# A change to a kernel

A Trainium2 kernel in raw Bass. Each change is traced through the code before it is run; then its result is given, and at the end why.

## The inputs

From the reference program:

~~~python
D_MODEL = 1024
BATCH = 1
SEQ = 256
DEPTH = 2
GRID_W = 64
CTX_LEN = 256
N_MIXERS = 2
N_ATTN_LAYERS = (DEPTH + 1) // 2
N_LRU_LAYERS = DEPTH // 2
HEAD_DIM = 64
N_HEADS = 16
N_KV_HEADS = 4
GROUP = N_HEADS // N_KV_HEADS
WINDOW = 128
ATTN_BLOCK = 128
ROPE_THETA = 10000.0
D_RNN = 1280
LRU_BLOCKS = 16
LRU_BLOCK_W = D_RNN // LRU_BLOCKS
CONV_W = 4
CONV_LEFT = 2
LRU_C = 8.0
N_EXPERTS = 64
TOP_K = 8
N_GROUPS = 8
TOPK_GROUPS = 4
D_EXPERT = 256
ROUTED_SCALE = 2.5
MOE_BLOCK = 128
RMS_EPS = 1e-6
kernel_name = 'hybrid_swa_sink_rglru_moe_dit'
~~~

The reference program's inputs, by name, type and shape:

~~~text
x: float32 [1, 256, 1024]
c: float32 [1, 1024]
ctx: float32 [1, 256, 1024]
c_ctx: float32 [1024]
ada_w: float32 [2, 1024, 6144]
ada_b: float32 [2, 6144]
norm1_g: float32 [2, 1024]
norm2_g: float32 [2, 1024]
attn_w_qkv: float32 [1, 1024, 1536]
attn_w_o: float32 [1, 1024, 1024]
attn_sink: float32 [1, 16]
lru_w_in: float32 [1, 1024, 2560]
lru_conv_w: float32 [1, 4, 1280]
lru_conv_b: float32 [1, 1280]
lru_wa: float32 [1, 2, 16, 80, 80]
lru_ba: float32 [1, 2, 1280]
lru_wx: float32 [1, 2, 16, 80, 80]
lru_bx: float32 [1, 2, 1280]
lru_lam: float32 [1, 2, 1280]
lru_w_out: float32 [1, 1280, 1024]
moe_router_w: float32 [2, 1024, 64]
moe_router_bias: float32 [2, 64]
moe_w_gate: float32 [2, 64, 1024, 256]
moe_w_up: float32 [2, 64, 1024, 256]
moe_w_down: float32 [2, 64, 256, 1024]
shared_w_gate: float32 [2, 1024, 256]
shared_w_up: float32 [2, 1024, 256]
shared_w_down: float32 [2, 256, 1024]
final_g: float32 [1024]
~~~

## The kernel

This version passes the check below. Parts that the changes do not touch are left out, as marked.

~~~python
import math
import concourse.bass as bass
from concourse import mybir
from contextlib import ExitStack
F32 = mybir.dt.float32
BF16 = mybir.dt.bfloat16
F32R = mybir.dt.float32r
I32 = mybir.dt.int32
U32 = mybir.dt.uint32
ALU = mybir.AluOpType
ACT = mybir.ActivationFunctionType
AX = mybir.AxisListType
P = 128
D = 1024
KD = D // P
SEQ = 256
CTX = 256
TOK = SEQ + CTX
LAT_TILES = SEQ // P
TILES = TOK // P
NMOD = 6
SH1, SC1, GATE1, SH2, SC2, GATE2 = range(NMOD)
# ... lines 23 to 26 left out
KV = 4
GROUP = HEADS // KV
HD = 64
QD = HEADS * HD
# ... lines 31 to 33 left out
SCALE = HD ** -0.5
NEG = -1e30
RNN = 1280
RB = 16
RW = RNN // RB
NB = RNN // P
HT = P // 2
def gate_tiles():
    tiles = []
    for j in range(RNN // HT):
        first, last = HT * j // RW * RW, (HT * j + HT - 1) // RW * RW + RW - 1
        tiles += [(j, k) for k in range(first // P, last // P + 1)]
    return tiles
GATE_TILES = gate_tiles()
# ... lines 48 to 73 left out
FIELD = {}
# ... lines 75 to 80 left out
    def __init__(self, eng, sem):
        self.eng, self.sem, self.n = eng, sem, 0
# ... lines 83 to 88 left out
class Core:
    def __init__(self, nc, stack, ins, table, out):
        self.nc, self.stack, self.ins, self.out = nc, stack, ins, out
        self.table_dram = table
        self.mod_rows = nc.dram_tensor("mod_rows", (2, 2, NMOD * D), F32, kind="Internal").ap()
        self.h2_rows = nc.dram_tensor("h2_rows", (TOK, D), F32, kind="Internal").ap()
        self.y_rows = nc.dram_tensor("y_rows", (TOK * TOPK, D), F32, kind="Internal").ap()
        self.mod_layer = 0
        self.sems = []
    def sem(self, name):
        self.sems.append(self.nc.alloc_semaphore(name=name))
        return self.sems[-1]
# ... lines 101 to 106 left out
    def mod_slots(self, first, n):
        return self.mods[:, first:first + n, :] if first < 8 else self.mods_rest[:, first - 8:first - 8 + n, :]
    def mod(self, t, m):
        return self.mod_slots(MOD_SLOT[self.mod_layer][t // LAT_TILES][m], 1)[:, 0, :]
    def mod_source(self, layer, stream, a, b):
        rows = self.mod_rows[layer, stream, a * D:b * D]
        return rows.partition_broadcast(P).rearrange("p (m d) -> p m d", d=D)
# ... lines 114 to 116 left out
class AdaGroups:
    W = 2 * D
    TILES = 4
    def __init__(self, g, tag, groups, bank, w, row, gains):
        self.g, self.groups, self.bank, self.bufs = g, groups, bank, len(w)
        self.count = len(groups) * KD
        self.w, self.row, self.gains = w, row, gains
        bufs = self.bufs
        self.w_in = [g.sem(f"{tag}_w_in{i}") for i in range(bufs)]
        self.small, self.used, self.added = g.sem(tag + "_small"), g.sem(tag + "_used"), g.sem(tag + "_added")
        self.ready, self.stored = g.sem(tag + "_ready"), g.sem(tag + "_stored")
    def scaled(self, n):
        part = self.groups[n][1]
# ... lines 130 to 132 left out
    def load_small(self, q):
        ins = self.g.ins
        for n, (layer, part) in enumerate(self.groups):
            for j in range(self.TILES):
                c0 = part * self.W + j * 512
# ... lines 138 to 143 left out
    def load(self, q, m):
        n, k = divmod(m, KD)
        layer, part = self.groups[n]
        if m >= self.bufs:
            q.wait_ge(self.used, m - self.bufs + 1)
        src = self.g.ins["ada_w"][layer].rearrange("(p k) n -> p k n", k=KD)[:, k, part * self.W:(part + 1) * self.W]
        q.dma_start(self.w[m % self.bufs], src).then_inc(self.w_in[m % self.bufs], 16)
    def project(self, pe, m):
        n, k = divmod(m, KD)
        if k == 0 and n:
            pe.wait_ge(self.added, n)
        pe.wait_ge(self.w_in[m % self.bufs], 16 * (m // self.bufs + 1))
        for j in range(self.TILES):
            last = pe.matmul(self.g.ps[32 * j:32 * j + 32, self.bank, :], self.g.cs[:, k, :], self.w[m % self.bufs][:, j * 512:(j + 1) * 512],
                             start=(k == 0), stop=(k == KD - 1))
        last.then_inc(self.used, 1)
    def finish(self, dve, n):
        dve.wait_ge(self.small, 16 * self.smalls())
        dve.wait_ge(self.used, KD * (n + 1))
        dve.tensor_tensor(self.row[:, n, :], self.g.ps[:, self.bank, :], self.row[:, n, :], ALU.add).then_inc(self.added, 1)
        dve.wait_ge(self.added, n + 1)
        if self.scaled(n):
            r = self.scaled(n)[0]
            dve.scalar_tensor_tensor(self.row[r, n, :], self.row[r, n, :], 1.0, self.gains[r, :], ALU.add, ALU.mult).then_inc(self.ready, 1)
        else:
            dve.sem_inc(self.ready, 1)
    def store(self, q, n):
        layer, part = self.groups[n]
        q.wait_ge(self.ready, n + 1)
        for s in range(2):
            for j in range(self.TILES):
                c0 = part * self.W + j * 512
                q.dma_start(self.g.mod_rows[layer, s:s + 1, c0:c0 + 512], self.row[32 * j + s:32 * j + s + 1, n, :]).then_inc(self.stored, 16)
    def wait_stored(self, q, n):
        q.wait_ge(self.stored, 16 * 2 * self.TILES * (n + 1))
def ada_phase(g):
    nc, ins = g.nc, g.ins
    with ExitStack() as st:
        sb = lambda n, s, d=F32: st.enter_context(nc.sbuf_tensor(n, s, d))
# ... lines 183 to 186 left out
        mod_in, x_in, consts = g.sem("mod_in0"), g.sem("x_in"), g.sem("consts")
        norm = NormRows(g, "n1", lambda t: g.mod(t, SH1), lambda t: g.mod(t, SC1))
        with nc.Block() as block:
            @block.sync
            def _(sp):
# ... lines 192 to 197 left out
                for stream in range(2):
                    sp.dma_start(g.mod_slots(2 * stream, 2), g.mod_source(0, stream, SH1, SC1 + 1)).then_inc(mod_in, 16)
# ... lines 200 to 206 left out
            def _(act):
# ... lines 208 to 213 left out
                for t in range(TILES):
                    norm.act(act, t)
            @block.tensor
            def _(pe):
                pe.wait_ge(c_silu, 2)
                for m in range(ada.count):
                    ada.project(pe, m)
            @block.vector
            def _(dve):
# ... lines 223 to 227 left out
                dve.tensor_copy(g.ident_bf[:], g.ident)
                dve.tensor_copy(g.mask_bf[:], g.field("mask"))
                dve.tensor_copy(g.before_bf[:], g.field("before"))
                ada.finish(dve, 0)
# ... lines 232 to 238 stand in the diff
        self.g, self.shift, self.gain = g, shift, gain
        self.squared, self.rooted = g.sem(tag + "_squared"), g.sem(tag + "_rooted")
        self.steps, self.ready = g.sem(tag + "_steps"), g.sem(tag + "_ready")
    def act(self, act, t):
        g = self.g
        act.activation(g.junk[:], g.x[:, t, :], ACT.Square, accum_out=g.sumsq[:, t:t + 1]).then_inc(self.squared, 1)
        act.wait_ge(self.squared, t + 1)
        act.activation(g.root[:, t:t + 1], g.sumsq[:, t:t + 1], ACT.Sqrt, bias=g.eps[:, 0:1], scale=1.0 / D).then_inc(self.rooted, 1)
    def dve(self, dve, t):
        g, h = self.g, self.g.h[:, t, :]
# ... lines 249 to 254 stand in the diff
            return
        rows.then_inc(self.steps, 1)
        dve.wait_ge(self.steps, 2 * t + 2)
        dve.tensor_tensor(h, h, self.shift(t), ALU.add).then_inc(self.ready, 1)
def qkv_phase(g, qT, kT, v):
    nc, ins = g.nc, g.ins
    PAIRS = HEADS // 2
    CH = 256
    NCH = QKV // CH
    HALF_Q = QD // 2
    with ExitStack() as st:
        sb = lambda n, s, d=F32: st.enter_context(nc.sbuf_tensor(n, s, d))
        h_hi = sb("n1_h_hi", [P, KD, TOK], F32R)
        h_lo = sb("n1_h_lo", [P, KD, TOK], F32R)
        w_hi = sb("qkv_w_hi", [P, 2, KD, CH], F32R)
        w_lo = sb("qkv_w_lo", [P, 2, KD, CH], F32R)
        w = qT[:].rearrange("p m c -> p (m c)").rearrange("p (q k c) -> p q k c", q=2, c=CH)
        qk = sb("qk", [P, TILES, QD + KVD])
        rot = g.h[:, 0, 0:CH]
        wide = lambda a: a.rearrange("p m d -> p (m d)")
        ada = AdaGroups(g, "ada1", [(0, 1), (0, 2)], 5, [wide(g.mods[:, 0:2, :]), wide(g.mods[:, 2:4, :]), wide(g.h[:, 2:4, :])],
                        g.h[:, 1, :].rearrange("p (n c) -> p n c", c=512), g.h[:, 0, 512:1024])
        g.mod_in = g.sem("mod_in1")
        w_ready = [g.sem(f"qkv_w_ready{q}") for q in range(2)]
# ... lines 279 to 281 left out
        hturned, h_high, h_split, hi_s, lo_s = (g.sem("qkv_" + n) for n in ("hturned", "h_high", "h_split", "hi_s", "lo_s"))
        projected, chain_s, kz = g.sem("qkv_projected"), g.sem("qkv_chain"), g.sem("k_zeroed")
        evac_a, evac_v = g.sem("qkv_evac_act"), g.sem("qkv_evac_dve")
        turned, turned_a, turned_v = g.sem("qk_turned"), g.sem("qk_turned_act"), g.sem("qk_turned_dve")
        jobs = [(c, t) for c in range(NCH) for t in range(TILES)]
        BANKS = 3
# ... lines 288 to 292 left out
        chunks = [("q", m) for m in range(PAIRS)] + [("k", m) for m in range(KV // 2)]
        def evacuated(eng, n):
            eng.wait_ge(evac_v if on_dve(n) else evac_a, count(n, on_dve(n)))
        with nc.Block() as block:
            @block.sync
            def _(sp):
                src = ins["attn_w_qkv"][0].rearrange("(p k) n -> p k n", k=KD)
                for n, (c, k0, k1) in enumerate(parts):
                    if c >= 2:
                        sp.wait_ge(lo_s, part_of(c - 2) + 1 if c > 2 else WPARTS)
                    done = w_first[n] if c == 0 else w_ready[c % 2]
                    if c < NCH - 2:
                        half, a = divmod(c, 2)
                        for s in range(2):
                            c0 = half * HALF_Q + s * (HALF_Q // 2) + a * (CH // 2)
                            sp.dma_start(w[:, c % 2, k0:k1, s * (CH // 2):(s + 1) * (CH // 2)],
                                         src[:, k0:k1, c0:c0 + CH // 2]).then_inc(done, 16)
                    else:
                        sp.dma_start(w[:, c % 2, k0:k1, :], src[:, k0:k1, c * CH:(c + 1) * CH]).then_inc(done, 16)
# ... lines 312 to 322 left out
            def _(act):
                def rows_high(t):
                    act.wait_ge(hturned, t + 1)
                    for b in range(2):
                        act.activation(h_hi[:, 4 * b:4 * b + 4, t * P:(t + 1) * P],
                                       g.ps[:, b, :].rearrange("p (k c) -> p k c", c=P), ACT.Copy).then_inc(h_high, 1)
                def weights_high(n):
                    c, k0, k1 = parts[n]
                    if c == 0:
                        act.wait_ge(w_first[n], 32)
                    else:
                        act.wait_ge(w_ready[c % 2], chunk_loaded(c))
                    if c >= 2:
                        act.wait_ge(projected, TILES * (c - 1))
                    act.activation(w_hi[:, c % 2, k0:k1, :], w[:, c % 2, k0:k1, :], ACT.Copy).then_inc(hi_s, 1)
# ... lines 338 to 344 left out
                for n, (c, t) in enumerate(jobs):
                    if not on_dve(n):
                        act.wait_ge(projected, n + 1)
                        dst = v[:, t, :] if c == NCH - 1 else qk[:, t, c * CH:(c + 1) * CH]
# ... lines 349 to 356 left out
            def _(dve):
                chain = Chain(dve, chain_s)
                def rows_low(t):
                    for b in range(2):
                        dve.wait_ge(h_high, 2 * t + b + 1)
                        part = (slice(None), slice(4 * b, 4 * b + 4), slice(t * P, (t + 1) * P))
                        dve.tensor_tensor(h_lo[part], g.ps[:, b, :].rearrange("p (k c) -> p k c", c=P),
                                          h_hi[part].bitcast(F32), ALU.subtract).then_inc(h_split, 1)
                def weights_low(n):
                    c, k0, k1 = parts[n]
                    dve.wait_ge(hi_s, n + 1)
                    dve.tensor_tensor(w_lo[:, c % 2, k0:k1, :], w[:, c % 2, k0:k1, :],
                                      w_hi[:, c % 2, k0:k1, :].bitcast(F32), ALU.subtract).then_inc(lo_s, 1)
# ... lines 370 to 379 left out
                for n, (c, t) in enumerate(jobs):
# ... lines 381 to 385 left out
                    c0, s0 = (FIELD[f][0] + t * HD for f in ("rope_c", "rope_s"))
# ... lines 387 to 416 left out
            def _(pe):
# ... lines 418 to 447 left out
                for m, (kind, i) in enumerate(chunks):
                    if m >= 2:
                        pe.wait_ge(turned_a if m % 2 else turned_v, m // 2)
                    for t in range(TILES):
                        src = qk[:, t, (QD if kind == "k" else 0) + i * P:(QD if kind == "k" else 0) + (i + 1) * P]
                        last = pe.transpose(g.ps[:, 6 + m % 2, t * P:(t + 1) * P], src, g.ident)
                    last.then_inc(turned, 1)
def attention_phase(g, qT, kT, v, o):
    nc, ins = g.nc, g.ins
# ... lines 457 to 461 left out
    with ExitStack() as st:
        sb = lambda n, s, d=F32: st.enter_context(nc.sbuf_tensor(n, s, d))
# ... lines 464 to 472 left out
        turned, evac_a, evac_v, mixed = g.sem("prob_turned"), g.sem("probT_act"), g.sem("probT_dve"), g.sem("mixed")
        chain_s, o_evac, sink_arg, sink_exp = g.sem("att_chain"), g.sem("o_evac"), g.sem("sink_arg"), g.sem("sink_exp")
        HALF = HEADS // 2
        with nc.Block() as block:
# ... lines 477 to 522 left out
            def _(dve):
# ... lines 524 to 538 left out
                def copy(w):
                    dve.wait_ge(turned, w + 1)
# ... lines 541 to 543 left out
                    dve.tensor_copy(probT[:, w % 2, k0:TOK], g.ps[:, T_BANK + w % 2, k0:TOK]).then_inc(evac_v, 1)
# ... lines 545 to 558 left out
            def _(act):
                def copy(w):
                    act.wait_ge(turned, w + 1)
# ... lines 562 to 564 left out
                    act.activation(probT[:, w % 2, k0:TOK], g.ps[:, T_BANK + w % 2, k0:TOK], ACT.Copy).then_inc(evac_a, 1)
                def sink_terms(n):
                    t, hs = n // 2, slice(n % 2 * HALF, (n % 2 + 1) * HALF)
                    act.wait_ge(sink_arg, n + 1)
                    act.activation(sinkexp[:, t, hs], sinkexp[:, t, hs], ACT.Exp).then_inc(sink_exp, 1)
                for u in range(len(units) + AHEAD):
                    if u < len(units):
# ... lines 572 to 575 left out
                        if u >= S_BANKS:
                            act.wait_ge(turned, u - S_BANKS + 1)
                        act.activation(prob[:, u % S_BANKS, k0:TOK], g.ps[:, u % S_BANKS, k0:TOK], ACT.Exp,
                                       bias=nbias[:, t, hd:hd + 1], scale=SCALE, accum_out=rowsum[:, t, hd:hd + 1]).then_inc(exped, 1)
# ... lines 580 to 584 left out
def project_phase(g, tag, w_dram, kp, nk, tiles, srcT=None, src=None, spare=None):
    rows = kp if srcT is None else srcT.shape[0]
    nc = g.nc
    with ExitStack() as st:
        sb = lambda n, s, d=F32: st.enter_context(nc.sbuf_tensor(n, s, d))
        w = sb(tag + "_w", [rows, nk, D])
        if srcT is None:
# ... lines 592 to 598 stand in the diff
        hturned, hT_done = g.sem(tag + "_hturned"), g.sem(tag + "_hT_done")
        g.h_stored, g.h_stores = h_stored, tiles
        norm = NormRows(g, tag + "_n2", lambda t: g.mod(t, SH2), lambda t: g.mod(t, SC2))
        turned_a, turned_v = g.sem(tag + "_turned_act"), g.sem(tag + "_turned_dve")
        gated_s, added = g.sem(tag + "_gated_s"), g.sem(tag + "_added")
# ... lines 604 to 610 left out
        with nc.Block() as block:
# ... lines 612 to 615 left out
            def _(pool):
                if rows > kp:
                    pad(pool, 1)
                if ada:
                    ada.load_small(pool)
                    for m in range(ada.count):
                        ada.load(pool, m)
# ... lines 623 to 625 left out
            def _(sp):
                for i in range(nk // WG):
                    if rows > kp:
                        sp.wait_ge(padded[i % 2], i // 2 + 1)
                    sp.dma_start(w[0:kp, WG * i:WG * (i + 1), :], w_dram[:, WG * i:WG * (i + 1), :]).then_inc(w_ready[i], 16)
                for t in range(tiles):
                    sp.wait_ge(norm.ready, t + 1)
                    sp.dma_start(g.h2_rows[t * P:(t + 1) * P, :], g.h[:, t, :]).then_inc(h_stored, 16)
            @block.tensor
            def _(pe):
                def turn_rows(t):
                    pe.wait_ge(norm.ready, t + 1)
# ... lines 638 to 641 left out
                    last.then_inc(hturned, 1)
                if src is not None:
                    for t in range(tiles):
# ... lines 645 to 649 left out
                        last.then_inc(turned, 1)
                for t in range(tiles):
# ... lines 652 to 656 left out
                    for k in range(nk):
                        if t == 0 and k % WG == 0:
                            pe.wait_ge(w_ready[k // WG], 16)
# ... lines 660 to 717 left out
class Routes:
    def __init__(self, sb, layer, tiles):
        n = f"l{layer}_"
        self.slot = sb(n + "slot", [P, tiles, EXPERTS])
        self.entry = sb(n + "entry", [P, tiles, EXPERTS, 3 * PIECES], BF16)
        self.expert = sb(n + "expert", [1, NBMAX], I32)
        self.count = sb(n + "count", [1, 1], I32)
class UnitRoutes:
    def __init__(self, sb, tiles):
        self.slot = sb("l0_slot", [P, tiles, EXPERTS])
        self.entry = sb("l0_entry", [P, tiles, EXPERTS, 3 * PIECES], BF16)
        self.owner = sb("l0_owner", [1, 2, NU], I32)
        self.count = sb("l0_count", [1, 1], I32)
class UnitWeights:
    def __init__(self, g, sb, routes):
        self.routes = routes
        self.wgu = sb("m0_wgu", [P, 2, 2, 2, KD, FE])
        self.wd = g.mods[:].rearrange("p m d -> p (m d)").rearrange("p (q s j d) -> p q s j d", q=2, s=2, d=D)
        self.gate_in, self.up_in, self.down_in = ([g.sem(f"m0_{n}_in{i}") for i in range(3)] for n in ("gate", "up", "down"))
        self.gate_w, self.up_w = (g.ins[n][0].rearrange("e (p k) f -> e p k f", k=KD) for n in ("moe_w_gate", "moe_w_up"))
        self.down_w = g.ins["moe_w_down"][0].rearrange("e (p j) d -> e p j d", j=KF)
# ... lines 739 to 760 left out
    def __init__(self, g, sb, layer):
        ins, tag = g.ins, f"m{layer}_"
        self.wgu = sb(tag + "wgu", [P, 2, 2, 2, KD, FE])
        self.wd = sb(tag + "wd", [P, 2, KF, D])
        self.gate_in, self.up_in = ([g.sem(f"{tag}{n}_in{q}") for q in range(2)] for n in ("gate", "up"))
        self.down_in = g.sem(f"{tag}down_in")
        self.gate_w, self.up_w = (ins[n][layer].rearrange("e (p k) f -> e p k f", k=KD) for n in ("moe_w_gate", "moe_w_up"))
        self.down_w = ins["moe_w_down"][layer].rearrange("e (p j) d -> e p j d", j=KF)
# ... lines 769 to 784 left out
    nc, ins = g.nc, g.ins
    tag = f"r{layer}"
    E, S = EXPERTS, slots_of(tiles)
    full = tiles * P // S
    with ExitStack() as st:
        sb = lambda n, s, d=F32: st.enter_context(nc.sbuf_tensor(f"{tag}_{n}", s, d))
        sem = lambda n: g.sem(f"{tag}_{n}")
# ... lines 792 to 822 left out
        turned, hidT_s, y_done, gated_s = sem("hid_turned"), sem("hidT_s"), sem("y_done"), sem("gated_s")
# ... lines 824 to 918 left out
                tok0 = g.field("tok")[:, 0:1, None].to_broadcast([P, tiles, E])
# ... lines 920 to 1001 left out
    nc, ins = g.nc, g.ins
    layer, tag = 0, "r0"
# ... lines 1004 to 1007 left out
        sb = lambda n, s, d=F32: st.enter_context(nc.sbuf_tensor(f"{tag}_{n}", s, d))
        sem = lambda n: g.sem(f"{tag}_{n}")
# ... lines 1010 to 1048 left out
        turned, hidT_s, y_done, gated_s = sem("hid_turned"), sem("hidT_s"), sem("y_done"), sem("gated_s")
# ... lines 1050 to 1154 left out
                tok0 = g.field("tok")[:, 0:1, None].to_broadcast([P, tiles, E])
# ... lines 1156 to 1160 left out
                dve.tensor_scalar(number[:], g.field("tok", E)[:, 0:1], 1.0, None, ALU.add).then_inc(number_s, 1)
# ... lines 1162 to 1285 left out
def unit_phase(g, tiles, routes, weights):
# ... lines 1287 to 1290 left out
    with ExitStack() as st:
        sb = lambda n, s, d=F32: st.enter_context(nc.sbuf_tensor(f"{tag}_{n}", s, d))
        sem = lambda n: g.sem(f"{tag}_{n}")
# ... lines 1294 to 1303 left out
        zeroed, issue = sem("zeroed"), sem("issue")
# ... lines 1305 to 1309 left out
        GU, YB, XB, HT, MB = 0, 1, 3, 5, 6
# ... lines 1311 to 1417 left out
                def project(bufs, a, loaded, count, done):
                    pe.wait_ge(loaded, count)
                    pe.sem_inc(issue, 1)
                    for k in range(KD):
                        for s in range(2):
                            last = pe.matmul(g.ps[half[s], GU, a * FE:(a + 1) * FE], xT[:, k, half[s]], wgu[:, bufs[s][0], bufs[s][1], a, k, :],
                                             start=(k == 0), stop=(k == KD - 1))
                    last.then_inc(done, 1)
# ... lines 1426 to 1521 left out
def expert_pair_phase(g, layer, tiles, routes, weights, total):
    nc = g.nc
    tag = f"m{layer}"
    S = slots_of(tiles)
    last_token = tiles * P - 1
    half = (slice(0, S), slice(S, 2 * S))
    with ExitStack() as st:
        sb = lambda n, s, d=F32: st.enter_context(nc.sbuf_tensor(f"{tag}_{n}", s, d))
        sem = lambda n: g.sem(f"{tag}_{n}")
# ... lines 1531 to 1544 left out
        gathered, zeroed, issue = sem("gathered"), sem("zeroed"), sem("issue")
# ... lines 1546 to 1550 left out
        put_done, added, far_s = sem("put_done"), sem("added"), sem("far_s")
# ... lines 1552 to 1560 left out
        with nc.Block() as block:
# ... lines 1562 to 1611 left out
            def _(pe):
# ... lines 1613 to 1643 left out
                def project(q, r, a, loaded, done, inside=None):
                    pe.wait_ge(loaded[q], 32 * r + 32)
                    pe.sem_inc(issue, 1)
                    for k in range(KD):
                        if k == KD // 2 and inside:
                            inside()
                        for s in range(2):
                            last = pe.matmul(g.ps[half[s], GU, a * FE:(a + 1) * FE], xT[:, k, half[s]], wgu[:, q, s, a, k, :],
                                             start=(k == 0), stop=(k == KD - 1))
                    last.then_inc(done, 1)
# ... lines 1654 to 1695 left out
            def _(act):
# ... lines 1697 to 1699 left out
                def step(i):
# ... lines 1701 to 1708 left out
                    act.activation(y_hi[:], g.ps[:, YB:YB + 2, :].rearrange("p a b -> p (a b)"), ACT.Copy).then_inc(y_high, 1)
# ... lines 1710 to 1716 left out
            def _(dve):
# ... lines 1718 to 1741 left out
                def add(i, n):
                    t, half_of_d = jobs[n]
                    part = total[:, t, half_of_d * 512:(half_of_d + 1) * 512]
                    dve.wait_ge(put_done, J * i + n + 1)
                    dve.tensor_tensor(part, part, g.ps[:, TB, :], ALU.add).then_inc(added, 1)
                def step(i):
# ... lines 1748 to 1764 left out
                    dve.tensor_tensor(y_lo[:], g.ps[:, YB:YB + 2, :].rearrange("p a b -> p (a b)"), y_hi[:].bitcast(F32), ALU.subtract).then_inc(y_low, 1)
# ... lines 1766 to 1773 left out
                dve.memset(total, 0.0).then_inc(added, 1)
                tokens(0)
                turns = rounds(dve)
                step(0)
                with dve.Fori(0, turns) as m:
                    step(2 * m + 1)
# ... lines 1780 to 1785 stand in the diff
    H = D // 2
    KH = TOPK // 2
    jobs = [(t, part) for t in range(tiles) for part in range(2)]
    with ExitStack() as st:
        sb = lambda n, s, d=F32: st.enter_context(nc.sbuf_tensor(f"{tag}_{n}", s, d))
        rows = sb("rows", [P, 4, KH, D])
        total = sb("total", [P, 2, D])
        rows_in = [g.sem(f"{tag}_rows_in{q}") for q in range(4)]
# ... lines 1794 to 1826 stand in the diff
                    pe.wait_ge(rows_in[2 * (t % 2)], 16 * (t // 2 + 1))
                    if t >= 2:
                        pe.wait_ge(merged, t - 1)
                    for k in range(KH):
                        for n in range(2):
                            last = pe.matmul(g.ps[:, 2 * (t % 2) + n, :], g.ident, rows[:, 2 * (t % 2), k, n * H:(n + 1) * H],
# ... lines 1833 to 1835 left out
            def _(act):
                for t in range(tiles):
                    act.wait_ge(added, t + 1)
                    norm.act(act, t)
            @block.vector
            def _(dve):
                for t in range(tiles):
# ... lines 1843 to 1849 left out
                    dve.tensor_tensor(sums, g.ps[:, 2 * (t % 2):2 * (t % 2) + 2, :].rearrange("p a b -> p (a b)"), sums, ALU.add).then_inc(merged, 1)
                    dve.wait_ge(merged, t + 1)
                    dve.tensor_tensor(sums, sums, gate2[t], ALU.mult).then_inc(scaled, 1)
# ... lines 1853 to 1859 stand in the diff
    nc = g.nc
    with ExitStack() as st:
        gain = st.enter_context(nc.sbuf_tensor("fin_gain", [P, D], F32))
        gain_in, stored = g.sem("fin_gain_in"), g.sem("fin_stored")
        scaled, added = g.sem("fin_scaled"), g.sem("fin_added")
        norm = NormRows(g, "nf", None, lambda t: gain[:])
        with nc.Block() as block:
            @block.sync
            def _(sp):
                sp.dma_start(gain[:], g.ins["final_g"].partition_broadcast(P)).then_inc(gain_in, 16)
                for t in range(tiles):
                    sp.wait_ge(norm.ready, t + 1)
                    sp.dma_start(g.out[0, t * P:(t + 1) * P, :], g.h[:, t, :]).then_inc(stored, 16)
                sp.wait_ge(stored, 16 * tiles)
            @block.scalar
            def _(act):
                for t in range(tiles):
                    act.wait_ge(added, t + 1)
                    norm.act(act, t)
            @block.vector
            def _(dve):
                for t in range(tiles):
                    dve.tensor_tensor(total[:, t, :], total[:, t, :], g.mod(t, GATE2), ALU.mult).then_inc(scaled, 1)
                    dve.wait_ge(scaled, t + 1)
                    dve.tensor_tensor(g.x[:, t, :], g.x[:, t, :], total[:, t, :], ALU.add).then_inc(added, 1)
                dve.wait_ge(gain_in, 16)
                for t in range(tiles):
                    norm.dve(dve, t)
BA, BX, LAM, CW, CB = 0, 2, 4, 6, 10
# ... lines 1889 to 1895 stand in the diff
    chunks = len(outs) * P // CH
    per_chunk = CH // P
    with ExitStack() as st:
        sb = lambda n, s, d=F32: st.enter_context(nc.sbuf_tensor(n, s, d))
        h_hi = sb("n3_h_hi", [P, KD, TOK], F32R)
        h_lo = sb("n3_h_lo", [P, KD, TOK], F32R)
# ... lines 1902 to 1916 stand in the diff
                    r0, r1 = max(RW * n, P * k), min(RW * n + RW, P * k + P)
                    c0, c1 = max(RW * n, HT * j), min(RW * n + RW, HT * j + HT)
                    if r0 < r1:
                        q.dma_start(dst[r0 - P * k:r1 - P * k, :, s, c0 - HT * j:c1 - HT * j],
                                    ins[name][0, :, n, r0 - RW * n:r1 - RW * n, c0 - RW * n:c1 - RW * n].rearrange("d c f -> c d f")).then_inc(landed, 16)
        pieces = sum(max(RW * n, P * k) < min(RW * n + RW, P * k + P) for j, k in GATE_TILES
                     for n in range(HT * j // RW, (HT * j + HT - 1) // RW + 1))
# ... lines 1924 to 1938 stand in the diff
                for i, name in enumerate(("lru_ba", "lru_bx", "lru_lam")):
                    pool.dma_start(praw[2 * NB * i:2 * NB * (i + 1), :], ins[name][0].rearrange("d (n c) -> (d n) c", c=P)).then_inc(par_in, 16)
# ... lines 1941 to 1947 stand in the diff
                gate_weights(pool, wx, "lru_wx", wx_in)
                pool.wait_ge(wx_in, 16 * pieces)
            @block.tensor
# ... lines 1951 to 1991 stand in the diff
                    ps = g.ps[:, n % BANKS, 0:TOK if main else SEQ]
                    if main:
                        q = i % 2
# ... lines 1995 to 1999 left out
                        act.activation(upad[:, q, :, LEFT:LEFT + SEQ], ps.rearrange("p (s c) -> p s c", s=2), ACT.Copy).then_inc(evac, 1)
                        act.wait_ge(evac, n + 1)
                        act.activation(uc[:, i, :].rearrange("p (s c) -> p s c", s=2), upad[:, q, :, 0:SEQ], ACT.Identity,
                                       bias=col(CB, i), scale=col(CW, i)).then_inc(tap0, 1)
                    else:
                        act.activation(gate[:, i, :], ps, ACT.Gelu_apprx_tanh).then_inc(evac, 1)
                    if n + SPLIT < len(outs):
                        weights_high(n + SPLIT)
# ... lines 2008 to 2028 stand in the diff
                for n, (main, i) in enumerate(outs):
                    if main:
                        q = i % 2
                        dve.wait_ge(tap0, i + 1)
                        u = uc[:, i, :].rearrange("p (s c) -> p s c", s=2)
                        for j in range(1, TAPS):
                            tap = dve.scalar_tensor_tensor(u, upad[:, q, :, j:j + SEQ], col(CW + j, i), u, ALU.mult, ALU.add)
# ... lines 2036 to 2038 left out
                    if n + LOW < len(outs):
                        weights_low(n + LOW)
def lru_scan_phase(g, par, uc, gate, hsum, wa, wx):
    nc, ins = g.nc, g.ins
# ... lines 2043 to 2049 left out
    with ExitStack() as st:
        sb = lambda n, s, d=F32: st.enter_context(nc.sbuf_tensor("ls_" + n, s, d))
        sem = lambda n: g.sem("ls_" + n)
# ... lines 2053 to 2055 left out
        r = g.mods[:].rearrange("p m d -> p (m d)").rearrange("p (n c) -> p n c", c=TOK)[:, 0:SLOTS, :]
        bu = sb("bu", [P, SLOTS, TOK])
        a = sb("a", [P, SLOTS, TOK])
# ... lines 2059 to 2069 left out
        with nc.Block() as block:
# ... lines 2071 to 2095 left out
            def _(act):
                act.activation(z[:], lam, ACT.Abs).then_inc(acts, 1)
                act.wait_ge(acts, 1)
                act.activation(z[:], z[:], ACT.Exp, scale=-1.0).then_inc(zs, 1)
# ... lines 2100 to 2197 left out
def backbone(nc, ins, table, out):
    with ExitStack() as stack:
        g = Core(nc, stack, ins, table, out)
        sb = lambda n, s, d=F32: stack.enter_context(nc.sbuf_tensor(n, s, d))
        g.table = sb("table", [P, TABLE_W])
        g.x = sb("x_stream", [P, TILES, D])
        g.ident_bf, g.before_bf, g.ones_bf = (sb(n, [P, P], BF16) for n in ("ident_bf", "before_bf", "ones_bf"))
        g.mask_bf = sb("mask_bf", [P, LAT_TILES * SEQ], BF16)
        g.ones = sb("ones", [P, P])
        g.eps = sb("eps", [P, 1])
        g.ps = stack.enter_context(nc.psum_tensor("ps", [P, 8, 512], F32))
        g.cs = sb("c_silu", [P, KD, 32])
        g.ident = g.field("ident")
        g.h = sb("h", [P, TILES, D])
# ... lines 2212 to 2217 stand in the diff
            turned = ExitStack()
            with ExitStack() as att:
                sb = lambda n, s, d=F32: att.enter_context(nc.sbuf_tensor(n, s, d))
                qT = sb("qT", [P, HEADS // 2, TOK])
                kT = sb("kT", [P, KV // 2, 2, TOK])
# ... lines 2223 to 2226 left out
                g.turned_rows(turned, "hT0", TILES)
                project_phase(g, "ao", ins["attn_w_o"][0].rearrange("(p k) n -> p k n", k=KD), P, KD, TILES, src=o, spare=(qT, kT, v))
            with ExitStack() as moe:
# ... lines 2230 to 2233 left out
                turned.close()
# ... lines 2235 to 2237 left out
        with ExitStack() as layer:
            turned = ExitStack()
            with ExitStack() as lru:
                sb = lambda n, s, d=F32: lru.enter_context(nc.sbuf_tensor(n, s, d))
                hsum = sb("hsum", [P, NB, SEQ])
                with ExitStack() as inner:
                    sb = lambda n, s, d=F32: inner.enter_context(nc.sbuf_tensor(n, s, d))
                    par = sb("par", [P, 11 * NB])
                    uc = sb("uc", [P, NB, TOK])
                    gate = sb("gate", [P, NB, SEQ])
                    wa, wx = (sb(n, [P, 2, len(GATE_TILES), HT]) for n in ("gates_wa", "gates_wx"))
# ... lines 2249 to 2264 left out
def shape_table():
# ... lines 2266 to 2285 left out
    for layer, tiles in enumerate((TILES, LAT_TILES)):
# ... lines 2287 to 2290 left out
    nf = HD // 4
    inv = np.exp(f(-math.log(ROPE_THETA)) * np.arange(nf, dtype=f) / f(nf)).astype(f)
    tok = np.arange(SEQ)
# ... lines 2294 to 2301 left out
def kernel(**inputs):
# ... lines 2303 to 2307 left out
    arrays, ins = {}, {}
    for name in _INS:
        a = _np.ascontiguousarray(inputs[name])
        arrays[f"in_{name}"] = a
        ins[name] = nc.dram_tensor(f"in_{name}", a.shape, _mybir.dt.from_np(a.dtype), kind="ExternalInput").ap()
    arrays["in_table"] = shape_table()
    table = nc.dram_tensor("in_table", arrays["in_table"].shape, F32, kind="ExternalInput").ap()
# ... lines 2315 to 2318 left out
~~~

## The check

Each version is built for the chip and then run in the instruction-level simulator with its race detector on. The run must end, and the outputs must be finite and agree with the reference within bounds. A version can fail by a data race, a semaphore race, a deadlock, NaN or inf, wrong values, a read of memory that it has not written, or a refusal by the build. The simulator fills memory that was never written with NaN and refuses most reads of bytes that still belong to an earlier tile. The race detector takes semaphore waits and drains, with what follows from them, as order. Queue order serves between TensorE's matmuls and transposes, except in the row-tile case below; on another engine it does not order a compute instruction's write after an earlier compute instruction's read, whatever the distance. It also counts as data races, when nothing orders them, two engines on one PSUM bank and 32-partition quadrant, reads included; two matmuls from different row tiles of one tiling mode into one bank and quadrant; and two Pool instructions in which different Q7 cores both read or both write the same 16 partitions, the cores being counted from each operand's start partition. A wait on an engine's compute instruction covers its earlier compute instructions. Most reads of SBUF or PSUM bytes last written under another tensor's name are refused, padding included.

## Change 1, to the kernel above

~~~diff
--- before.py
+++ after.py
@@ -232,7 +232,7 @@
                 dve.wait_ge(mod_in, 32)
                 for t in range(TILES):
                     norm.dve(dve, t)
-MOD_LOADS1 = [(0, 0, 0, 2), (6, 1, 0, 2), (2, 0, 2, 6)]
+MOD_LOADS1 = [(2, 0, 2, 6)]
 MOD_SLOT = [([0, 1, 4, 5, 8, 9], [2, 3, 6, 7, 10, 11]), ([0, 1, 2, 3, 4, 5], [6, 7])]
 class NormRows:
     def __init__(self, g, tag, shift, gain):
@@ -249,6 +249,9 @@
         dve.wait_ge(self.rooted, t + 1)
         dve.reciprocal(g.rstd[:, t:t + 1], g.root[:, t:t + 1]).then_inc(self.steps, 1)
         dve.wait_ge(self.steps, 2 * t + 1 if self.shift else t + 1)
+        if self.gain is None:
+            dve.tensor_scalar(h, g.x[:, t, :], g.rstd[:, t:t + 1], None, ALU.mult).then_inc(self.ready, 1)
+            return
         rows = dve.scalar_tensor_tensor(h, g.x[:, t, :], g.rstd[:, t:t + 1], self.gain(t), ALU.mult, ALU.mult)
         if self.shift is None:
             rows.then_inc(self.ready, 1)
@@ -592,7 +595,7 @@
             srcT = sb(tag + "_srcT", [P, KD, tiles * P])
         gated = src[:, 0:2, :] if src is not None else sb(tag + "_gated", [P, 2, D])
         WG = 2
-        late_mods = MOD_LOADS1[2:] if g.mod_layer else []
+        late_mods = MOD_LOADS1 if g.mod_layer else []
         mod_in = g.sem(tag + "_mod_in")
         w_ready = [g.sem(f"{tag}_w_ready{i}") for i in range(nk // WG)]
         turned, done, h_stored = g.sem(tag + "_turned"), g.sem(tag + "_done"), g.sem(tag + "_h_stored")
@@ -1780,6 +1783,16 @@
                     step(2 * m + 2)
                 for n in range(J):
                     add(2 * turns, n)
+class LruWeights:
+    CH = 2 * P
+    RAW = 4
+    def __init__(self, g):
+        self.src = g.ins["lru_w_in"][0].rearrange("(p k) n -> p k n", k=KD)
+        self.w = g.mods[:].rearrange("p m d -> p (m d)").rearrange("p (q k c) -> p q k c", q=self.RAW, c=self.CH)
+        self.ready = [g.sem(f"li_w_ready{q}") for q in range(self.RAW)]
+    def load(self, sp, c):
+        c0 = (RNN + c * self.CH) % (2 * RNN)
+        sp.dma_start(self.w[:, c % self.RAW, :, :], self.src[:, :, c0:c0 + self.CH]).then_inc(self.ready[c % self.RAW], 16)
 def combine_phase(g, layer, tiles):
     nc = g.nc
     tag = f"c{layer}"
@@ -1794,33 +1807,23 @@
         summed, pe_summed, scaled = g.sem(f"{tag}_summed"), g.sem(f"{tag}_pe_summed"), g.sem(f"{tag}_scaled")
         halved, merged = g.sem(f"{tag}_halved"), g.sem(f"{tag}_merged")
         src = g.y_rows[0:tiles * P * TOPK, :].rearrange("(t p k) d -> t p k d", p=P, k=TOPK)
-        added, mod_in, stored = g.sem(f"{tag}_added"), g.sem(f"{tag}_mod_in"), g.sem(f"{tag}_stored")
+        added = g.sem(f"{tag}_added")
+        g.lru_in = LruWeights(g)
         gate2 = [g.mod(t, GATE2) for t in range(tiles)]
-        if layer == 0:
-            g.mod_layer = 1
-            norm = NormRows(g, "n3", lambda t: g.mod(t, SH1), lambda t: g.mod(t, SC1))
-        else:
-            gain = sb("gain", [P, D])
-            norm = NormRows(g, "nf", None, lambda t: gain[:])
+        g.mod_layer = 1
+        norm = NormRows(g, "n3", None, None)
+        g.mcol_in = g.sem("n3_mcol_in")
         with nc.Block() as block:
             @block.sync
             def _(sp):
-                def load_mods():
-                    for dst, stream, a, b in MOD_LOADS1[0:2]:
-                        sp.dma_start(g.mod_slots(dst, b - a), g.mod_source(1, stream, a, b)).then_inc(mod_in, 16)
+                for stream in range(2):
+                    sp.dma_start(g.mcol[:, stream, :, :], g.mod_rows[1, stream, 0:2 * D].rearrange("(m p k) -> p m k", p=P, k=KD)).then_inc(g.mcol_in, 16)
                 for n, (t, part) in enumerate(jobs):
                     if n >= 4:
                         sp.wait_ge(pe_summed if part == 0 else summed, t - 1)
                     sp.dma_start(rows[:, n % 4, :, :], src[t][:, part * KH:(part + 1) * KH, :]).then_inc(rows_in[n % 4], 16)
-                    if n == 1 and layer == 0:
-                        load_mods()
-                    if n == 1 and layer == 1:
-                        sp.dma_start(gain[:], g.ins["final_g"].partition_broadcast(P)).then_inc(mod_in, 16)
-                if layer == 1:
-                    for t in range(tiles):
-                        sp.wait_ge(norm.ready, t + 1)
-                        sp.dma_start(g.out[0, t * P:(t + 1) * P, :], g.h[:, t, :]).then_inc(stored, 16)
-                    sp.wait_ge(stored, 16 * tiles)
+                for c in range(LruWeights.RAW):
+                    g.lru_in.load(sp, c)
             @block.tensor
             def _(pe):
                 for t in range(tiles):
@@ -1853,7 +1856,6 @@
                     dve.wait_ge(scaled, t + 1)
                     dve.tensor_tensor(g.x[:, t, :], g.x[:, t, :], sums, ALU.add).then_inc(added, 1)
                     if t:
-                        dve.wait_ge(mod_in, 32 if layer == 0 else 16)
                         norm.dve(dve, t - 1)
                 norm.dve(dve, tiles - 1)
 def finish_phase(g, tiles, total):
@@ -1889,7 +1891,7 @@
 def lru_in_phase(g, par, uc, gate, hsum, wa, wx):
     nc, ins = g.nc, g.ins
     CH = 2 * P
-    RAW, SPLIT, LOW, BANKS = 4, 3, 2, 4
+    RAW, SPLIT, LOW, BANKS = LruWeights.RAW, 3, 2, 4
     PAD = SEQ + TAPS - 1
     PAR = 96 + 14
     outs = [(True, n) for n in range(NB)] + [(False, n) for n in range(NB)]
@@ -1902,15 +1904,21 @@
         w_hi = sb("lru_w_hi", [P, SPLIT, KD, P], F32R)
         w_lo = sb("lru_w_lo", [P, LOW, KD, P], F32R)
         praw = sb("lru_praw", [PAR, P])
-        w = g.mods[:].rearrange("p m d -> p (m d)").rearrange("p (q k c) -> p q k c", q=RAW, c=CH)
+        w, w_ready = g.lru_in.w, g.lru_in.ready
+        hm = g.h[:].rearrange("p t d -> p (t d)").rearrange("p (s k c) -> p s k c", s=2, k=KD)
+        mod_a, mod_v = g.sem("li_mod_act"), g.sem("li_mod_dve")
         upad = hsum[:].rearrange("p n c -> p (n c)")[:, 0:4 * PAD].rearrange("p (q s c) -> p q s c", q=2, s=2)
-        w_ready = [g.sem(f"li_w_ready{q}") for q in range(RAW)]
         hturned, h_high, h_split, hi_s, lo_s = (g.sem("li_" + n) for n in ("hturned", "h_high", "h_split", "hi_s", "lo_s"))
         par_in, par_turned, par_s = g.sem("li_par_in"), g.sem("li_par_turned"), g.sem("li_par_s")
         done, evac, padz, chain_s = g.sem("li_done"), g.sem("li_evac"), g.sem("li_padz"), g.sem("li_chain")
         conv, tap0, zeroed, wa_in, wx_in = (g.sem("li_" + n) for n in ("conv", "tap0", "zeroed", "wa_in", "wx_in"))
         col = lambda s, n: par[:, s * NB + n:s * NB + n + 1]
         raw = lambda n: w[:, n // per_chunk % RAW, :, n % per_chunk * P:(n % per_chunk + 1) * P]
+        def turned(s, k):
+            return g.ps[:, 4 * s + k // 2, k % 2 * SEQ:(k % 2 + 1) * SEQ]
+        def mod_rows_of(s, k):
+            return hm[:, s, k, :]
+        ACT_FIRST = [0, 4, 1, 5, 2, 6, 3, 7]
         def gate_weights(q, dst, name, landed):
             for s, (j, k) in enumerate(GATE_TILES):
                 for n in range(HT * j // RW, (HT * j + HT - 1) // RW + 1):
@@ -1924,15 +1932,11 @@
         with nc.Block() as block:
             @block.sync
             def _(sp):
-                src = ins["lru_w_in"][0].rearrange("(p k) n -> p k n", k=KD)
-                for c in range(chunks):
-                    if c >= RAW:
-                        sp.wait_ge(lo_s, per_chunk * (c - RAW + 1))
-                    c0 = (RNN + c * CH) % (2 * RNN)
-                    sp.dma_start(w[:, c % RAW, :, :], src[:, :, c0:c0 + CH]).then_inc(w_ready[c % RAW], 16)
-                    if c == RAW - 1:
-                        sp.wait_ge(zeroed, 1)
-                        gate_weights(sp, wa, "lru_wa", wa_in)
+                sp.wait_ge(zeroed, 1)
+                gate_weights(sp, wa, "lru_wa", wa_in)
+                for c in range(RAW, chunks):
+                    sp.wait_ge(lo_s, per_chunk * (c - RAW + 1))
+                    g.lru_in.load(sp, c)
                 sp.wait_ge(wa_in, 16 * pieces)
             @block.gpsimd
             def _(pool):
@@ -1941,7 +1945,7 @@
                 pool.dma_start(praw[CW * NB:(CW + TAPS) * NB, :], ins["lru_conv_w"][0].rearrange("j (n c) -> (j n) c", c=P)).then_inc(par_in, 16)
                 pool.dma_start(praw[CB * NB:(CB + 1) * NB, :], ins["lru_conv_b"][0].rearrange("(n c) -> n c", c=P)).then_inc(par_in, 16)
                 pool.memset(upad, 0.0).then_inc(padz, 1)
-                pool.wait_ge(h_split, 2 * TILES)
+                pool.wait_ge(h_split, 2 * KD)
                 pool.memset(wa[:], 0.0).then_inc(zeroed, 1)
                 pool.memset(wx[:], 0.0).then_inc(zeroed, 1)
                 pool.wait_ge(zeroed, 2)
@@ -1951,41 +1955,54 @@
             def _(pe):
                 for t in range(TILES):
                     for k in range(KD):
-                        last = pe.transpose(g.ps[:, 2 * t + k // 4, (k % 4) * P:(k % 4 + 1) * P], g.h[:, t, k::KD], g.ident)
+                        last = pe.transpose(turned(t // 2, k)[:, t % 2 * P:(t % 2 + 1) * P], g.h[:, t, k::KD], g.ident)
                     last.then_inc(hturned, 1)
-                pe.wait_ge(h_split, 2 * TILES)
+                def project(n, tok):
+                    pe.wait_ge(lo_s, n + 1)
+                    for k in range(KD):
+                        for m, (wp, h) in enumerate(((w_hi, h_hi), (w_hi, h_lo), (w_lo, h_hi))):
+                            last = pe.matmul(g.ps[:, n % BANKS, tok], wp[:, n % (LOW if m == 2 else SPLIT), k, :], h[:, k, tok],
+                                             start=(k == 0 and m == 0), stop=(k == KD - 1 and m == 2))
+                    return last
+                for s in range(2):
+                    pe.wait_ge(h_split, KD * (s + 1))
+                    for n in range(LOW):
+                        last = project(n, slice(s * SEQ, (s + 1) * SEQ))
+                        if s == 1:
+                            last.then_inc(done, 1)
                 for n, (main, i) in enumerate(outs):
-                    width = TOK if main else SEQ
-                    pe.wait_ge(lo_s, n + 1)
                     if n >= BANKS:
                         pe.wait_ge(evac, n - BANKS + 1)
-                    for k in range(KD):
-                        for m, (wp, h) in enumerate(((w_hi, h_hi), (w_hi, h_lo), (w_lo, h_hi))):
-                            last = pe.matmul(g.ps[:, n % BANKS, 0:width], wp[:, n % (LOW if m == 2 else SPLIT), k, :], h[:, k, 0:width],
-                                             start=(k == 0 and m == 0), stop=(k == KD - 1 and m == 2))
-                    last.then_inc(done, 1)
+                    if n >= LOW:
+                        project(n, slice(0, TOK if main else SEQ)).then_inc(done, 1)
                     if n == 0:
                         pe.wait_ge(par_in, 80)
                         pe.transpose(g.ps[:, 7, 0:PAR], praw[:], g.ident[0:PAR, 0:PAR]).then_inc(par_turned, 1)
             @block.scalar
             def _(act):
-                def rows_high(t):
-                    act.wait_ge(hturned, t + 1)
-                    for b in range(2):
-                        act.activation(h_hi[:, 4 * b:4 * b + 4, t * P:(t + 1) * P],
-                                       g.ps[:, 2 * t + b, :].rearrange("p (k c) -> p k c", c=P), ACT.Copy).then_inc(h_high, 1)
+                def rows_high(s):
+                    act.wait_ge(hturned, 2 * s + 2)
+                    for k in range(KD):
+                        if k // 4 == 1:
+                            act.activation(mod_rows_of(s, k), turned(s, k), ACT.Identity,
+                                           bias=g.mcol[:, s, 0, k:k + 1], scale=g.mcol[:, s, 1, k:k + 1]).then_inc(mod_a, 1)
+                    for k in ACT_FIRST:
+                        if k // 4 == 1:
+                            act.wait_ge(mod_a, 4 * s + k - 3)
+                        else:
+                            act.wait_ge(mod_v, 4 * s + k + 1)
+                        act.activation(h_hi[:, k, s * SEQ:(s + 1) * SEQ], mod_rows_of(s, k), ACT.Copy).then_inc(h_high, 1)
                 def weights_high(n):
                     c = n // per_chunk
                     act.wait_ge(w_ready[c % RAW], 16 * (c // RAW + 1))
                     if n >= SPLIT:
                         act.wait_ge(done, n - SPLIT + 1)
                     act.activation(w_hi[:, n % SPLIT, :, :], raw(n), ACT.Copy).then_inc(hi_s, 1)
+                weights_high(0)
+                act.wait_ge(g.mcol_in, 32)
                 rows_high(0)
+                weights_high(1)
                 rows_high(1)
-                weights_high(0)
-                rows_high(2)
-                rows_high(3)
-                weights_high(1)
                 weights_high(2)
                 for n, (main, i) in enumerate(outs):
                     act.wait_ge(done, n + 1)
@@ -2008,21 +2025,26 @@
             @block.vector
             def _(dve):
                 chain = Chain(dve, chain_s)
-                def rows_low(t):
-                    for b in range(2):
-                        dve.wait_ge(h_high, 2 * t + b + 1)
-                        part = (slice(None), slice(4 * b, 4 * b + 4), slice(t * P, (t + 1) * P))
-                        dve.tensor_tensor(h_lo[part], g.ps[:, 2 * t + b, :].rearrange("p (k c) -> p k c", c=P),
-                                          h_hi[part].bitcast(F32), ALU.subtract).then_inc(h_split, 1)
+                def rows_low(s):
+                    dve.wait_ge(hturned, 2 * s + 2)
+                    for k in range(4):
+                        dve.tensor_scalar(mod_rows_of(s, k), turned(s, k),
+                                          g.mcol[:, s, 1, k:k + 1], g.mcol[:, s, 0, k:k + 1], ALU.mult, ALU.add).then_inc(mod_v, 1)
+                    for n, k in enumerate(ACT_FIRST):
+                        dve.wait_ge(h_high, KD * s + n + 1)
+                        part = (slice(None), k, slice(s * SEQ, (s + 1) * SEQ))
+                        dve.tensor_tensor(h_lo[part], mod_rows_of(s, k), h_hi[part].bitcast(F32), ALU.subtract).then_inc(h_split, 1)
                 def weights_low(n):
                     dve.wait_ge(hi_s, n + 1)
                     if n >= LOW:
                         dve.wait_ge(done, n - LOW + 1)
                     dve.tensor_tensor(w_lo[:, n % LOW, :, :], raw(n), w_hi[:, n % SPLIT, :, :].bitcast(F32), ALU.subtract).then_inc(lo_s, 1)
-                for t in range(TILES):
-                    rows_low(t)
-                for n in range(LOW):
-                    weights_low(n)
+                dve.wait_ge(g.mcol_in, 32)
+                weights_low(0)
+                for s in range(2):
+                    rows_low(s)
+                    if s == 0:
+                        weights_low(1)
                 dve.wait_ge(par_turned, 1)
                 dve.tensor_copy(par[:], g.ps[:, 7, 0:PAR]).then_inc(par_s, 1)
                 dve.wait_ge(par_s, 1)
@@ -2212,6 +2234,7 @@
         g.junk = sb("squares", [P, D], BF16)
         g.sumsq, g.root, g.rstd = (sb(n, [P, TILES]) for n in ("sumsq", "root", "rstd"))
         g.mods = sb("mods", [P, 8, D])
+        g.mcol = sb("n3_mcol", [P, 2, 2, KD])
         with ExitStack() as layer:
             g.mods_rest = layer.enter_context(nc.sbuf_tensor("mods_rest", [P, 4, D], F32))
             ada_phase(g)
~~~

### Trace

1. The hunks in order.
   - `MOD_LOADS1` keeps only slots 2..5 (stream 0, parts 2..5).
   - `NormRows.dve` gains a branch for `gain is None`.
   - `late_mods` takes the whole list.
   - `LruWeights` is new: a view of `g.mods`, four `li_w_ready` semaphores and `load`.
   - `combine_phase` loads `g.mcol` and chunks 0..3, and loses `mod_in`, `stored` and the layer-1 branch.
   - `lru_in_phase` gets `hm` over `g.h`, `mod_a`, `mod_v`, `turned`, a new PSUM layout, a split `project`, new row loops on ScalarE and VectorE, and a new SP order.
   - `backbone` allocates `n3_mcol`.

2. Late loads. `MOD_LOADS1[2:]` was `[(2, 0, 2, 6)]`, and the new whole list is the same single entry, so the counts and slots of the projection phase stay. Slots 0, 1, 6 and 7 held SH1 and SC1 for n3 only, and that norm now uses neither. This closes.

3. Norm without gain. With `shift` None the reciprocal is the only increment of `steps`: for t=0 the wait is 1, for t=3 it is 4. `tensor_scalar` takes an fp32 `[P,1]` scalar with `None` second, the form used for `number`. It writes `g.h[:, t, :]` and increments `ready` once. `h` now holds x·rstd.

4. Can the early weight loads overwrite modulations that combine still reads? `gate2` is built before `g.mod_layer = 1`. `MOD_SLOT[0]` gives GATE2 slots 9 and 11, which lie in `mods_rest`. `LruWeights.w` covers 4·8·256 = 8192 floats, exactly the 8 slots of `g.mods`. Its earlier user, `wd` of the expert phase, ended in an earlier block. Nothing printed in combine reads `g.mods` any more. The name remains `mods`, so the later read is under the name written.

5. Are the column modulations in the right places? The source is `"(m p k) -> p m k"`: partition p, column k holds d = 8p+k. The transpose reads `g.h[:, t, k::KD]`, whose p-th column is d = 8p+k. m=0 is the shift. m=1 is the scale, already stored as (1+scale)·gain by `finish`. The destination `[128,2,8]` matches the source shape. ScalarE uses bias 0 and scale 1; VectorE multiplies by 1, then adds 0. Both agree. `mod_rows[1]` was read by this same block without a wait before; the change only advances the read within the block, past row loads that supplied no wait either. Both readers wait for `mcol_in` at 32, the full sum of two DMAs, as the Trainium skill's DMA page demands.

6. `hm` over live `g.h`. For s=0 it covers floats 0..2047, rows t=0 and 1; for s=1, rows t=2 and 3. Writers wait `hturned` at 2s+2, thus 2 and 4, one increment coming after all eight transposes of a t. The transposes reading those rows are therefore complete before the overwrite.

7. PSUM while turning. Stream 0 uses banks 0..3, stream 1 banks 4..7, with two 256-float columns per bank. VectorE reads k=0..3, banks 4s and 4s+1; ScalarE reads k=4..7, banks 4s+2 and 4s+3. TensorE meanwhile turns t=2,3 in banks 4..7 while stream 0 is read. The two readers never share a bank.

8. Counts of the row loops. `mod_a` for k=4..7 is 1..4, then 5..8: the wait `4*s+k-3` gives exactly these. `mod_v` for k=0..3 is 1..4, then 5..8: `4*s+k+1`. `h_high` follows `ACT_FIRST` on both sides: 1..8, then 9..16. VectorE's read of its own `hm` k=0 waits `h_high` 2, whose ScalarE copy waited `mod_v` 1, so the read-after-write is carried by semaphores. ScalarE's `hm` k=4 is covered by `h_high` 1. Each closes.

9. First projections. TensorE waits `h_split` 8 and then writes banks 0 and 1, columns 0:256. `h_split` 8 follows all `h_high` of stream 0, hence the earlier PSUM reads of both engines. For s=1 it waits 16 and writes columns 256:512 of the same banks. Does the second `start` destroy the first half? The Trainium skill's PSUM page says the start clears bits across the bank, not data. The stream 0 group in that bank is already complete, so nothing accumulates there again. `done` increments only for s=1, giving 1 and 2.

10. Deadlock around the splits. ScalarE: high(0), rows(0), high(1), rows(1), high(2). VectorE: low(0), rows(0), low(1), rows(1). low(0) needs `hi_s` 1, issued first. Rows(0) on ScalarE need `mod_v` 1..4, which VectorE issues before its `h_high` waits. low(1) needs `hi_s` 2, which follows ScalarE rows(0) and needs nothing further from VectorE. Rows(1) follow likewise. TensorE s=0, n=1 needs `lo_s` 2, available before rows(1). No cycle.

11. Loop after the prelude. At n=0 only the parameter transpose goes to bank 7; its previous readers ended by `h_split` 16. VectorE reaches the `par_turned` wait after `lo_s` 2, so TensorE can arrive. n=2 waits `lo_s` 3, from low(2) with `done` 1 satisfied. High(3) overwrites `w_hi` slot 0 after `done` 1, which implies `lo_s` 1. n=4 waits `evac` 1 and reuses bank 0. The last, n=19, waits `evac` 16 and uses bank 3, width 256.

12. SP and chunks. The wait for `zeroed` 1 needs `h_split` 16, which needs only chunk 0, already issued in combine. Chunk 4 waits `lo_s` 2, chunk 9 waits 12; both imply that ScalarE and VectorE finished with the slot. `w_ready[0]` reaches 16, 32, 48 for chunks 0, 4, 8, and each increment follows the earlier waits through `lo_s`. The columns start at (1280+256c) mod 2560, as before.

13. Operands and space. `Identity` with pointer bias and scale from PSUM to SBUF is legal. `hm[:, s, k, :]`, `turned` and `h_hi[part]` are all `[128,256]`. `mcol` adds 128 bytes per partition. Semaphores grow by one net; the total cannot be formed from the printed lines. Nothing after `lru_in` is shown needing the old contents of `g.h`.

14. Forecast. The riskiest new access is the overwrite of `g.h` through `hm` while TensorE turns it; `wait_ge(hturned, 2 * s + 2)` closes it. Next is the split accumulation in banks 0 and 1, closed by groups that run one after another. The remaining doubt lies in the unprinted backbone lines and the semaphore total. A pass is expected.

Verdict before the run: it passes the check (chance of passing: 88 in 100).

### Result

The version passed the check. It also gave the right result on a Trainium2 chip.

## Why change 1 passed

A near version failed with a data race:

~~~text
RaceCondition: Single-core race (core 0)
WRITE(h) without proper synchronization with prior op READ(h) which is PE instruction #4271, but this WRITE is only synchronized with PE instructions through #4270.
Prior Instruction I-6477 :  PE Matmult out=[dt.float32@ps_set+2048:[[4096, 128], [1, 128]]] in=[dt.float32@table_set:[[1781, 128], [1, 128]], dt.float32@h_set+2048:[[4096, 128], [8, 128]]] start_tensor_calc=True stop_tensor_calc=True is_transpose=True tile_size=(128, 128) tile_position=(0, 0) 
[cut]
~~~

From that version to this one:

~~~diff
--- before.py
+++ after.py
@@ -1906,5 +1906,5 @@
         praw = sb("lru_praw", [PAR, P])
         w, w_ready = g.lru_in.w, g.lru_in.ready
-        hm = g.h[:].rearrange("p t d -> p (t d)").rearrange("p (k c) -> p k c", k=KD)
+        hm = g.h[:].rearrange("p t d -> p (t d)").rearrange("p (s k c) -> p s k c", s=2, k=KD)
         mod_a, mod_v = g.sem("li_mod_act"), g.sem("li_mod_dve")
         upad = hsum[:].rearrange("p n c -> p (n c)")[:, 0:4 * PAD].rearrange("p (q s c) -> p q s c", q=2, s=2)
@@ -1918,5 +1918,5 @@
             return g.ps[:, 4 * s + k // 2, k % 2 * SEQ:(k % 2 + 1) * SEQ]
         def mod_rows_of(s, k):
-            return hm[:, k, s * SEQ:(s + 1) * SEQ]
+            return hm[:, s, k, :]
         ACT_FIRST = [0, 4, 1, 5, 2, 6, 3, 7]
         def gate_weights(q, dst, name, landed):
~~~

The easiest place to break is the reuse of `g.h`. ScalarE and VectorE write modulated columns over it through `hm` while TensorE may still be transposing tiles 2 and 3. For s=0 both wait only `wait_ge(hturned, 2 * s + 2)`, which is 2, so only tiles 0 and 1 are released. With `(s k c)` and `hm[:, s, k, :]`, stream 0 occupies floats 0..2047, exactly those two tiles. Stream 1 occupies 2048..4095 and waits for 4.

The near version had `(k c)` with 512 floats per k, and `hm[:, k, s * SEQ:(s + 1) * SEQ]`. For s=0, k=4..7 began at floats 2048, 2560, 3072 and 3584, inside tiles 2 and 3.

The message shows PE instruction #4271 reading `h_set+2048` with step 8 and writing `ps_set+2048`. That is t=2, k=0, turned into bank 4. The writer was ordered only through #4270, consistent with the last transpose of tile 1. The printed part of the message does not name the writer; it is likely ScalarE's `mod_rows_of(0, 4)`, since VectorE's k=0..3 stayed below float 2048.

The deciding rule comes from the check and the message: a write needs a wait that covers the other engine's earlier read. This version passed the simulator and gave the right result on a chip.

The trace in hindsight. Step 6 decided it: it mapped each stream of `hm` to its two tiles and matched the waits 2 and 4.

Step 8 gets one count wrong. "VectorE's read of its own `hm` k=0 waits `h_high` 2" is false: k=0 stands at n=0 and waits 1. "ScalarE's `hm` k=4 is covered by `h_high` 1" holds, since its write comes before the copy of k=0 on ScalarE; in the code it stands at n=1 and waits 2.

Step 3 calls the operand "the form used for `number`", but that line passes the immediate 1.0, not a `[P,1]` operand.

Step 4's end of `wd`, step 5's scaled rows (the body of `scaled`) and who ordered `mod_rows` rest partly on left-out lines. The result settles these and the open semaphore total of step 13 for this build.

To carry over. When a buffer is overwritten in place while another engine still reads later parts of it, work out the float range of each write under the new view and compare it with the tiles that the awaited semaphore count has released.
